# A change to a kernel

A Trainium2 kernel in raw Bass. Each change is traced through the code before it is run; then its result is given, and at the end why.

## The inputs

From the reference program:

~~~python
D_MODEL = 1024
BATCH = 1
SEQ = 512
DEPTH = 1
HEAD_DIM = 64
D_MIX = D_MODEL
D_CONV = D_MIX // 2
D_ATTN = D_MIX - D_CONV
N_HEADS = D_ATTN // HEAD_DIM
CONV_WIDTH = 3
DILATED_BRANCHES = ((128, 1), (512, 4), (2048, 16))
BLOCK = 128
D_FF = ((-(-8 * D_MODEL // 3) + 255) // 256) * 256
D_IN = 3 * D_CONV + 3 * D_ATTN
EPS = 1e-6
SSM_WIDTH = D_MODEL // 2
SSM_GROUP = 16
SSM_GROUPS = SSM_WIDTH // SSM_GROUP
SSM_STATE = 64
SSM_CHUNK_MAX = 512
DT_MIN = 1e-3
DT_MAX = 1e-1
ATTN_HEADS = 8
ATTN_WIDTH = ATTN_HEADS * HEAD_DIM
IDX_HEADS = 8
IDX_DIM = 64
IDX_SCALE = (IDX_HEADS * IDX_DIM) ** -0.5
TOPK_MAX = 256
Q_BLOCK = 128
RMS_EPS = 1e-6
IN_WIDTHS = (
    SSM_WIDTH,
    SSM_WIDTH,
    ATTN_WIDTH,
    HEAD_DIM,
    HEAD_DIM,
    ATTN_WIDTH,
    IDX_HEADS * IDX_DIM,
    IDX_DIM,
    IDX_HEADS,
    D_MODEL,
    D_MODEL,
)
IN_COLS = sum(IN_WIDTHS)
IN_SPLITS = tuple(int(s) for s in np.cumsum(IN_WIDTHS)[:-1])
_drawn_inputs = setup_inputs
def setup_inputs(seed=0):
    out = dict(first_inputs(seed))
    for name, value in second_inputs(seed + 1).items():
        if name != "x":
            out[name + "_2"] = value
    return out
def setup_inputs(seed=0):
    import zlib
    import numpy as np
    out = dict(_drawn_inputs(seed))
    spreads = {}
    factors = {'norm_g_2': 8.0,
     'b_mod_2': 8.0,
     'a_re_2': 64.0,
     'a_im_2': 64.0,
     'b_re_2': 64.0,
     'b_im_2': 64.0,
     'c_re_2': 64.0,
     'c_im_2': 64.0,
     'log_dt_2': 64.0,
     'b_glu_2': 57.596}
    for name, (base, spread) in spreads.items():
        noise = np.random.default_rng([zlib.crc32(name.encode()), seed]).standard_normal(out[name].shape)
        drawn = base * np.exp(spread * noise) if base else spread * noise
        out[name] = __import__('jax').numpy.asarray(drawn.astype(out[name].dtype))
    for name, factor in factors.items():
        out[name] = (out[name] * factor).astype(out[name].dtype)
    return out
~~~

## The kernel

This version passes the check below. Parts that the changes do not touch are left out, as marked.

~~~python
import concourse.bass as bass
from concourse import mybir
from contextlib import ExitStack
import numpy as np
F32 = mybir.dt.float32
F32R = mybir.dt.float32r
I32 = mybir.dt.int32
ALU = mybir.AluOpType
ACT = mybir.ActivationFunctionType
AX = mybir.AxisListType
P = 128
S = 512
TB = S // P
D = 1024
KD = D // P
HALF = D // 2
KH = HALF // P
HD = 64
NPAIR = 4
FF = ((-(-8 * D // 3) + 255) // 256) * 256
KF = FF // P
# ... lines 22 to 29 left out
LEVELS = 9
# ... lines 31 to 36 left out
N_WO = N_MIX + 24
N_FF = N_WO + KD
N_DN = N_FF + 2 * KF
N_KV = N_DN + KF
N_IX = N_KV + 2
N_S5 = N_IX + 2 * NPAIR
N_AT = N_S5 + 24
N_AB = N_AT + 8
N_O2 = N_AB + 8
N_END = N_O2 + KD
GATE, ZA, XA = (0, 1, 3, 4), 2, 5
CB = [0, 128, 384, 768, 1280]
OFF = [0, 512, 896, 1152, 1280]
V_GMIX, V_CONV, V_GCONV, V_GATT, V_GFFN, V_C, V_NG, V_BMOD, V_BGLU, V_DSK, V_FG, V_GQ, V_GK = \
    0, 8, 20, 24, 28, 36, 44, 52, 76, 84, 88, 96, 97
NV1 = 98
W_ARE, W_AIM, W_LDT = 0, 16, 32
NV2 = 48
C_ID, C_DG, C_BD, C_M1, C_END = 0, 128, 256, 384, 896
def constants():
# ... lines 57 to 62 left out
    bd = (i // HD == j // HD) * 1.0
    return np.concatenate([np.eye(P), dg, bd, m1], 1).astype(np.float32)
def gfree_count(n):
    return n // 2 - (KF // 2 if n >= N_KV else 0)
class Steps:
    def __init__(self, eng, sem):
        self.eng, self.sem, self.base, self.k, self.i, self.per = eng, sem, 0, 0, None, 0
    def mark(self, ins):
        ins.then_inc(self.sem, 1)
        self.k += 1
        return self.k
    def need(self, k=None):
        k = self.k if k is None else k
        self.eng.wait_ge(self.sem, self.base + k if self.i is None else self.i * self.per + (self.base + k))
    def enter(self, i, per):
        self.base, self.k, self.i, self.per = self.base + self.k, 0, i, per
    def leave(self, times):
        assert self.k == self.per, ("steps in the loop's body", self.k)
        self.base, self.k, self.i = self.base + self.per * times, 0, None
def program(nc, io):
# ... lines 83 to 87 left out
    with ExitStack() as ctx:
# ... lines 89 to 96 left out
        def sem(name):
            return ctx.enter_context(nc.semaphore(name))
        PB = [ctx.enter_context(nc.psum_tensor(f"bank{b}", [P, S], F32)) for b in range(8)]
# ... lines 100 to 107 left out
        vec, svec = at("vec", [P, NV1]), at("svec", [P, NV2])
        ones = at("ones", [P, P])
        epst = at("epst", [P, 1])
        csil, mod, gs = at("csil", [P, KD]), at("mod", [P, 3 * KD]), at("gs", [P, KD])
# ... lines 112 to 131 left out
        nt1, nt2 = at("nt1", [P, S], F32, A0 + 4096), at("nt2", [P, S], F32, A0 + 6144)
# ... lines 133 to 149 left out
        qn, kn = at("qn", [P, S], F32, B0 + 20480), at("kn", [P, S], F32, B0 + 22528)
# ... lines 151 to 156 left out
        ss1 = at("ss1", [P, S], F32, B0 + 38912)
# ... lines 158 to 169 left out
        pw = at("pw", [P, 2, LEVELS, NCH], F32, B0 + 43008)
        vt2 = at("vt2", [P, TB, HD], F32, B0 + 43008)
        wtok = at("wtok", [P, TB, 8], F32, B0 + 44032)
        assert B0 + 44160 <= nc.sbuf_usable_end
        x_in = [sem(f"x_in{t}") for t in range(TB)]
        cst_in, mask_in, glu_full, vec_in, vecp_in, svec_in, s5_in, out_done = (
            sem(n) for n in ("cst_in", "mask_in", "glu_full", "vec_in", "vecp_in", "svec_in", "s5_in", "out_done"))
        w_full = [sem(f"w_full{s}") for s in range(2)]
        hi_done, lo_done = sem("hi_done"), sem("lo_done")
        slot_used = sem("slot_used")
        gfree = [sem(f"gfree{s}") for s in range(2)]
        m_full = [sem(f"m_full{s}") for s in range(2)]
        m_used = sem("m_used")
        vstep, astep, pstep = sem("vstep"), sem("astep"), sem("pstep")
        pe_pre, vec_cp, init_v, init_p = (sem(n) for n in ("pe_pre", "vec_cp", "init_v", "init_p"))
        r0d, xt_mm, xt_done, sq0_rdy, sq0_used, h1f, h1h, h1_done, vec_rdy, s5_cv = (
            sem(n) for n in ("r0d", "xt_mm", "xt_done", "sq0_rdy", "sq0_used", "h1f", "h1h", "h1_done", "vec_rdy",
                             "s5_cv"))
        ss_mm, ss_rd, rs_rdy, qn_rdy = (sem(n) for n in ("ss_mm", "ss_rd", "rs_rdy", "qn_rdy"))
        vtr, vt_done, ych = sem("vtr"), sem("vt_done"), sem("ych")
        sc_ready, sc_free, nm, ex, pn = (sem(n) for n in ("sc_ready", "sc_free", "nm", "ex", "pn"))
        tr_mm, t_free, pv, o_free, yo_rdy = (sem(n) for n in ("tr_mm", "t_free", "pv", "o_free", "yo_rdy"))
        ssum, ssm, rr, nt_done = (sem(n) for n in ("ssum", "ssm", "rr", "nt_done"))
# ... lines 193 to 198 stand in the diff
        kdup, bd_rdy, s5_tr, s5_ev, bb_rdy, rot_rdy = (
            sem(n) for n in ("kdup", "bd_rdy", "s5_tr", "s5_ev", "bb_rdy", "rot_rdy"))
        kv_tr, kv_ev, ix_ready, relu_rdy, r_used = (sem(n) for n in ("kv_tr", "kv_ev", "ix_ready", "relu_rdy", "r_used"))
        xa_rdy, bu_done, bu_free, h_rdy, y_mm, y_free, yg_rdy, ya_h, ya_done = (
            sem(n) for n in ("xa_rdy", "bu_done", "bu_free", "h_rdy", "y_mm", "y_free", "yg_rdy", "ya_h", "ya_done"))
        e_full = [sem(f"e_full{s}") for s in range(2)]
        e_used = sem("e_used")
        th_rdy, y2h, y2_done, ybh, yb_done = (
            sem(n) for n in ("th_rdy", "y2h", "y2_done", "ybh", "yb_done"))
        mg_rdy, mgh, mg_done = sem("mg_rdy"), sem("mgh"), sem("mg_done")
        x3_rdy, xf_rdy, xf_tr, ot_done, r_fin = (sem(n) for n in ("x3_rdy", "xf_rdy", "xf_tr", "ot_done", "r_fin"))
        fin = [sem(f"fin{t}") for t in range(TB)]
# ... lines 211 to 213 left out
        class Slot:
            def __init__(self, first, j=0, per=0, i=0):
                c = first + j
                self.par = c % 2
                self.n = c + per * i if isinstance(i, int) else i * per + c
                self.half = c // 2 + per // 2 * i if isinstance(i, int) else i * (per // 2) + c // 2
                self.gf = self.half - (KF // 2 if c >= N_KV else 0)
            def next(self, k=2):
                s = Slot(0)
                s.par, s.n, s.half, s.gf = self.par, self.n + k, self.half + k // 2, self.gf + k // 2
                return s
        def settled(eng):
            eng.nop(nofuse=True)
        def freed(eng, s):
            eng.wait_ge(gfree[s.par], s.gf + 1)
# ... lines 229 to 304 left out
        def _(pool):
# ... lines 306 to 309 left out
            for r, v in ((V_GQ, g_q), (V_GK, g_k)):
                for e in range(2):
                    pool.dma_start(row1[r:r + 1, e * HD:(e + 1) * HD], v).then_inc(vecp_in, 16)
# ... lines 313 to 348 left out
            pool.wait_ge(slot_used, N_DN + KF)
# ... lines 350 to 390 left out
        def _(pe):
            mm = nc.tensor.matmul
# ... lines 393 to 405 left out
            def project(s, m=P):
                together([(s, m)])
            def together(slots, each=None):
                for s, m in slots:
                    wait(pe, gfree[s.par], s.gf)
                    pe.wait_ge(lo_done, s.n + 1)
                for k in range(KD):
                    if each is not None:
                        pe.wait_ge(each, k + 1)
                    for s, m in slots:
                        o, a, b = PB[s.par][0:m, :], wH[s.par][:, k * P:k * P + m], wL[s.par][:, k * P:k * P + m]
                        mm(o, a, hH[:, k, :], start=(k == 0), stop=False)
                        mm(o, a, hL[:, k, :], start=False, stop=False)
                        ins = mm(o, b, hH[:, k, :], start=False, stop=(k == KD - 1))
                        if k == KD - 1:
                            ins.then_inc(slot_used, 1)
# ... lines 422 to 446 left out
            for s in (y_mm, y_mm, ix_ready, xf_tr):
                pe.nop().then_inc(s, 1)
# ... lines 449 to 460 left out
            for k in range(KD):
                pe.wait_ge(sq0_rdy, k + 1)
                mm(PB[0][:], ones[:], (sqx, a32)[k % 2][:], start=(k == 0), stop=(k == KD - 1),
# ... lines 464 to 468 left out
            def qkv(first, i):
                for j in range(3):
                    project(Slot(first, j, 6, i))
            def head_sums(a, ks):
                freed(pe, ks)
                pe.wait_ge(sc_free, a * 8 + 4)
                for e, sq in enumerate((sqq, sqk)):
                    mm(SB[e][:], bdones, sq[:], start=True, stop=True).then_inc(ss_mm, 1)
            def mix(i, last):
                for j in range(3):
                    project(Slot(3, j, 6, i))
# ... lines 480 to 483 left out
                scores(i, qn, kn)
                if not last:
                    qkv(6, i)
                if last:
                    for s in range(2):
                        pe.wait_ge(gfree[s], Slot(N_WO, s).gf)
                        out_half(Slot(N_WO, s), 0)
                pe.wait_ge(vt_done, i + 1)
                attend(i, vtok, lambda hh: slice(HD * hh, HD * hh + HD))
                if not last:
                    head_sums(i + 1, Slot(7, 0, 6, i))
            def out_half(sl, half):
                pe.wait_ge(lo_done, sl.n + 1)
                o = PB[sl.par + 2 * half]
                for k in range(half * KH, half * KH + KH):
# ... lines 499 to 501 left out
                    mm(o[:], blk(wH[sl.par], k), mixH[:, k, :], start=a, stop=False)
                    mm(o[:], blk(wH[sl.par], k), mixL[:, k, :], start=False, stop=False)
                    ins = mm(o[:], blk(wL[sl.par], k), mixH[:, k, :], start=False, stop=z)
                if half:
                    ins.then_inc(slot_used, 1)
            together([(Slot(0), P), (Slot(1), P)], h1_done)
            project(Slot(2))
            freed(pe, Slot(0, 2))
            head_sums(0, Slot(1))
            with pe.Fori(0, NPAIR - 1) as i:
                mix(i, False)
            mix(NPAIR - 1, True)
            pe.wait_ge(ssum, 1)
            mm(PB[4][:], ones[:], ssc[:], start=True, stop=True).then_inc(ssm, 1)
            pe.wait_ge(ssum, 2)
            mm(PB[5][:], ones[:], ssa[:], start=True, stop=True).then_inc(ssm, 1)
            for s in range(2):
                out_half(Slot(N_WO, s), 1)
            with pe.Fori(1, KD // 2) as i:
                for s in range(2):
                    sl = Slot(N_WO, s, 2, i)
# ... lines 523 to 538 stand in the diff
                    pe.wait_ge(lo_done, sl.n + 1)
                    kf = i * 2 + s
                    rh, rl = (t[:, bass.ds(kf, 1), :].rearrange("p k t -> p (k t)") if not isinstance(i, int)
                              else t[:, kf, :] for t in (aH, aL))
                    if first:
                        pe.wait_ge(a_done, kf + 1)
                    for d in (range(KD) if not first or s else (2, 3, 4, 5, 6, 7, 0, 1)):
# ... lines 546 to 551 stand in the diff
                        if z and d < KD - 1:
                            ins.then_inc(dn_done, 1)
                    ins.then_inc(slot_used, 1)
            down(0, True, False)
            with pe.Fori(1, KF // 2 - 1) as i:
                down(i, False, False)
            down(KF // 2 - 1, False, True)
            for d in range(KD):
                pe.wait_ge(sq2_rdy, d + 1)
                mm(PB[0][:], ones[:], (sqx, a32)[d % 2][:], start=(d == 0), stop=(d == KD - 1),
# ... lines 562 to 565 left out
            together([(Slot(N_KV, 0), P), (Slot(N_KV, 1), NKI)], h2_done)
# ... lines 567 to 576 left out
            with pe.Fori(0, NPAIR) as i:
                project(Slot(N_IX, 0, 2, i))
                project(Slot(N_IX, 1, 2, i))
                freed(pe, Slot(N_IX, 0, 2, i))
                for hh in range(2):
                    r = slice(HD * hh, HD * hh + HD)
                    for b in range(1, TB):
                        u = 3 * hh + b - 1
                        pe.wait_ge(relu_rdy, i * 6 + (u + 1))
                        mm(SB[u % 2][:, 0:P * (b + 1)], qn[r, blkc(b)], k2[r, 0:P * (b + 1)],
                           start=True, stop=True).then_inc(ix_ready, 1)
            project(Slot(N_S5))
# ... lines 589 to 591 left out
            def y_out(j, c):
                pe.wait_ge(h_rdy, j * 4 + (c + 2))
                if c == 0:
                    pe.wait_ge(y_free, j + 1)
                    mm(OB[:], dgS[:], xaS[:], start=True, stop=False, skip_group_check=True)
                for e, h in enumerate(((hr0, hr1)[c % 2], (hi0, hi1)[c % 2])):
                    ins = mm(OB[:], cpS[:, c, e, :], h[:], start=False, stop=(c == 3 and e == 1), skip_group_check=True)
# ... lines 599 to 610 left out
            def s5(j, last):
# ... lines 612 to 620 left out
                if not last:
                    project(Slot(N_S5 + 1, XA, 6, j))
                    b_in(j + 1, 0)
                else:
                    project(Slot(N_AT))
                y_out(j, 3)
            b_in(0, 0)
            with pe.Fori(0, KH - 1) as j:
                s5(j, False)
            s5(KH - 1, True)
            freed(pe, Slot(N_AT))
            pe.wait_ge(bu_free, NCH + 2)
            pe.wait_ge(y_free, KH + 1)
            scores(NPAIR, qn, kn)
# ... lines 635 to 638 left out
            def att(i, last):
                sl = Slot(N_AT + 1, 0, 2, i)
                pe.wait_ge(gfree[1], sl.gf)
                products(sl, [(2 * k + e, yaH[:, k, :], yaL[:, k, :], PB[1 + 2 * e][:], k == 0, k == KH - 1)
                              for e in range(2) for k in range(KH)])
                if not last:
                    project(Slot(N_AT + 1, 1, 2, i))
                else:
                    pe.wait_ge(gfree[0], Slot(N_AB).gf)
# ... lines 648 to 651 left out
                attend(i + NPAIR, vt2, lambda hh: slice(0, HD))
                if not last:
                    freed(pe, Slot(N_AT + 1, 1, 2, i))
                    scores(i + (NPAIR + 1), qn, kn)
            with pe.Fori(0, NPAIR - 1) as i:
# ... lines 657 to 660 left out
            pe.wait_ge(gfree[1], Slot(N_AB, 1).gf)
            pe.wait_ge(yb_done, KH)
            products(Slot(N_AB, 1), ab_terms(1, 0, range(KH)) + ab_terms(1, 1, range(KH)))
            with pe.Fori(1, KD // 2) as i:
                for s in range(2):
                    sl = Slot(N_AB, s, 2, i)
                    pe.wait_ge(gfree[s], sl.gf)
                    products(sl, ab_terms(s, 0, range(KH)) + ab_terms(s, 1, range(KH)))
            def to_tokens(i):
                for s in range(2):
# ... lines 671 to 677 stand in the diff
                project(Slot(N_O2, 3, 2, i))
            to_tokens(KD // 2 - 1)
            pe.wait_ge(ssum, 4)
            for t in range(TB):
                ins = mm(PB[4][:, t:t + 1], gr[:, blkc(t)], ones[:, 0:1], start=True, stop=True)
            ins.then_inc(ssm, 1)
        @block.scalar
        def _(act):
            A = nc.scalar.activation
            def copy(o, i_, scale=1.0):
                return A(o, i_, ACT.Copy, scale=scale)
            def split_hi(s):
                act.wait_ge(w_full[s.par], s.half * 16 + 16)
                wait(act, slot_used, s.n - 1)
                copy(wH[s.par][:], raw[s.par][:]).then_inc(hi_done, 1)
            def used(s):
                act.wait_ge(slot_used, s.n + 1)
            def rsqrt(o, ps, scale, k, done):
                act.wait_ge(ssm, k)
# ... lines 697 to 707 left out
            for v, r, n in [(g_mix, V_GMIX, 8), (g_conv_out, V_GCONV, 4), (g_attn_out, V_GATT, 4), (g_ffn, V_GFFN, 8),
                            (c_2, V_C, 8), (norm_g_2, V_NG, 8), (b_mod_2, V_BMOD, 24), (b_glu_2, V_BGLU, 8),
                            (d_skip_2, V_DSK, 4)]:
                act.dma_start(row1[r:r + n, :], v.rearrange("a (n p) -> (a n) p", p=P)).then_inc(vec_in, 16)
            load_set(6)
            for k in range(KD):
                act.wait_ge(xt_done, k + 1)
# ... lines 715 to 727 stand in the diff
            act.wait_ge(vec_rdy, 1)
            A(csil[:], vec[:, V_C:V_C + KD], ACT.Silu).then_inc(trig_a, 1)
            act.wait_ge(trig_r, 1)
            A(sp[:, 6:8, :], sp[:, 4:6, :], ACT.Sin).then_inc(trig_a, 1)
            def qkv(first, i, a):
# ... lines 733 to 735 left out
                for sl, dst, sq in ((s[0], qraw, sqq), (s[1], kraw, sqk)):
                    used(sl)
                    copy(dst[:], PB[sl.par][:])
                    A(sq[:], PB[sl.par][:], ACT.Square).then_inc(gfree[sl.par], 1)
                    split_hi(sl.next())
                used(s[2])
                wait(act, vtr, a)
                copy(vT[:], PB[s[2].par][:]).then_inc(gfree[s[2].par], 1)
            def head_rsqrt(a):
                for e, r in enumerate((rq, rk)):
                    act.wait_ge(ss_mm, a * 2 + (e + 1))
                    A(r[:], SB[e][:], ACT.Ln, bias=epst[:, 0:1], scale=1.0 / HD).then_inc(ss_rd, 1)
# ... lines 748 to 757 left out
            def p_evac(a):
                for hh in range(2):
                    for kb in range(TB):
                        act.wait_ge(tr_mm, a * 8 + (4 * hh + kb + 1))
                        n = S - P * kb
                        copy(pT[:, hh, OFF[kb]:OFF[kb + 1]], TBANK[kb][:, 0:n]).then_inc(t_free, 1)
            def mix(i, last):
                head_rsqrt(i)
                u, gc, gb = (Slot(3, j, 6, i) for j in range(3))
                used(u)
                if not (isinstance(i, int) and i == 0):
                    wait(act, ych, i + 1)
                copy(u_s[:], PB[u.par][:]).then_inc(gfree[u.par], 1)
                split_hi(u.next())
                used(gc)
                split_hi(gc.next())
                used(gb)
                split_hi(gb.next())
                freed(act, gb)
                A(sqc[:], yc[:], ACT.Square)
                A(dyn(mixH, i), yc[:], ACT.Identity, scale=vec[:, bass.ds(i + V_GCONV, 1)]).then_inc(ych, 1)
                act.wait_ge(vtr, i + 1)
                copy(vtok[:].rearrange("p b n -> p (b n)"), PB[3][:]).then_inc(vt_done, 1)
# ... lines 781 to 789 left out
                A(dyn(mixH, i + KH), OB[:], ACT.Identity, scale=vec[:, bass.ds(i + V_GATT, 1)]).then_inc(o_free, 1)
            def dyn(t, k):
                return t[:, k, :] if isinstance(k, int) else t[:, bass.ds(k, 1), :].rearrange("p k t -> p (k t)")
            for s, n in ((t_free, 4), (ych, 1), (y_free, 1), (o_free, 1)):
                for _ in range(n):
                    act.nop().then_inc(s, 1)
# ... lines 796 to 803 left out
            with act.Fori(0, KD // 2) as i:
                for s in range(2):
# ... lines 806 to 810 left out
                    A(dyn(hH, d), dyn(xT, d), ACT.Identity, scale=vec[:, bass.ds(d + V_GFFN, 1)]).then_inc(x1h, 1)
            rsqrt(r1[:], PB[4][:], 1.0 / D, 3, rr)
            with act.Fori(0, KF) as i:
# ... lines 814 to 821 left out
                copy(dyn(aH, i), a32[:]).then_inc(ah_rdy, 1)
# ... lines 823 to 834 left out
            for d in range(KD):
                act.wait_ge(h2f, d + 1)
                A(hH[:, d, :], (sg, a32)[d % 2][:], ACT.Identity, bias=mod[:, d:d + 1]).then_inc(h2h, 1)
# ... lines 838 to 840 left out
            copy(kvraw[:], PB[0][:]).then_inc(gfree[0], 1)
            split_hi(kv.next())
            used(ki)
            copy(kiraw[0:NKI, :], PB[1][0:NKI, :]).then_inc(gfree[1], 1)
            split_hi(ki.next())
            for e in range(2):
                act.wait_ge(s5_tr, e + 3)
                copy(bbT[:, e].rearrange("p k n -> p (k n)"), PB[6 + e][:]).then_inc(s5_ev, 1)
            act.wait_ge(kv_tr, 1)
            copy(vt2[:], PB[3][:].rearrange("p (b n) -> p b n", b=TB)[:, :, HD:2 * HD]).then_inc(kv_ev, 1)
            act.wait_ge(kv_tr, 2)
            copy(wtok[:], PB[2][:].rearrange("p (b n) -> p b n", b=TB)[:, :, HD:HD + 8]).then_inc(kv_ev, 1)
            act.nop().then_inc(relu_rdy, 1)
            act.nop().then_inc(relu_rdy, 1)
            with act.Fori(0, NPAIR) as i:
                q, z = Slot(N_IX, 0, 2, i), Slot(N_IX, 1, 2, i)
                used(q)
                wait(act, ix_ready, i * 6 + 1)
                copy(qn[:], PB[0][:]).then_inc(gfree[0], 1)
                split_hi(q.next())
                used(z)
# ... lines 862 to 868 left out
                A(dyn(szb, i), PB[1][:], ACT.Silu).then_inc(gfree[1], 1)
                split_hi(z.next())
            xa = Slot(N_S5)
            used(xa)
            copy(xaS[:], PB[xa.par][:]).then_inc(xa_rdy, 1)
            act.wait_ge(xa_rdy, 1)
            act.nop().then_inc(gfree[xa.par], 1)
            split_hi(xa.next())
            def s5(j, last):
                for c in range(4):
                    s = Slot(N_S5 + 1, GATE[c], 6, j)
                    used(s)
                    A(dyn((tga, tgb)[c % 2], j * 2 + c // 2), PB[s.par][:], ACT.Tanh, scale=0.5).then_inc(gfree[s.par], 1)
                    if last and c == 3:
                        act.wait_ge(glu_full, 16)
                    split_hi(s.next())
                    if c == 1:
                        s = Slot(N_S5 + 1, ZA, 6, j)
                        used(s)
                        A(dyn(sza, j), PB[s.par][:], ACT.Silu).then_inc(gfree[s.par], 1)
                        split_hi(s.next())
                if not last:
                    s = Slot(N_S5 + 1, XA, 6, j)
                    used(s)
                    copy(xaS[:], PB[s.par][:]).then_inc(xa_rdy, 1)
                    act.wait_ge(xa_rdy, j + 2)
                    act.nop().then_inc(gfree[s.par], 1)
                    split_hi(s.next())
                act.wait_ge(y_mm, j * 4 + 6)
                wait(act, ya_done, j + 1)
                A(yg[:], OB[:], ACT.Gelu_apprx_tanh).then_inc(y_free, 1)
                act.wait_ge(y_free, j + 2)
                copy(dyn(yaH, j), yg[:]).then_inc(ya_h, 1)
            with act.Fori(0, KH - 1) as j:
                s5(j, False)
            s5(KH - 1, True)
            load_set(0)
            q = Slot(N_AT)
            used(q)
            copy(qn[:], PB[0][:], HD ** -0.5).then_inc(gfree[0], 1)
            split_hi(q.next())
            def att(i, last):
                softmax(i + NPAIR)
                s = Slot(N_AT + 1, 0, 2, i)
                used(s)
                if not last:
                    act.wait_ge(glu_full, i * 16 + 32)
                split_hi(s.next())
                A(thg[:], PB[3][:], ACT.Tanh, bias=hbg[:, bass.ds(i, 1)], scale=0.5).then_inc(th_rdy, 1)
                freed(act, s)
                copy(dyn(y2H, i), dyn(sza, i), 0.5).then_inc(y2h, 1)
                if not last:
                    s = Slot(N_AT + 1, 1, 2, i)
                    used(s)
                    copy(qn[:], PB[0][:], HD ** -0.5).then_inc(gfree[0], 1)
                p_evac(i + NPAIR)
                if not last:
                    split_hi(s.next())
                act.wait_ge(o_free, i + (NPAIR + 1) + 1)
                copy(dyn(ybH, i), dyn(szb, i)).then_inc(ybh, 1)
            with act.Fori(0, NPAIR - 1) as i:
                att(i, False)
            att(NPAIR - 1, True)
            with act.Fori(0, KD // 2) as i:
                for s in range(2):
                    sl = Slot(N_AB, s, 2, i)
                    used(sl)
                    split_hi(sl.next())
                for e in range(2):
                    act.wait_ge(mg_rdy, i * 2 + (e + 1))
                    copy(dyn(hH, i * 2 + e), dyn(tga, i * 2 + e), 0.5).then_inc(mgh, 1)
            def out2(i, last):
                for s in range(2):
                    sl, d = Slot(N_O2, s, 2, i), i * 2 + s
                    if not last:
                        used(sl)
                        split_hi(sl.next())
# ... lines 946 to 948 left out
                    A((t3, t4)[s][:], dyn(xT, d), ACT.Identity, scale=vec[:, bass.ds(d + V_FG, 1)]).then_inc(xf_rdy, 1)
            with act.Fori(0, KD // 2 - 1) as i:
# ... lines 951 to 953 left out
            act.wait_ge(ssm, 4)
# ... lines 955 to 962 left out
        def _(dve):
            v = nc.vector
            TT, TS, STT = v.tensor_tensor, v.tensor_scalar, v.scalar_tensor_tensor
# ... lines 966 to 972 left out
            def split_lo(s):
                dve.wait_ge(hi_done, s.n + 1)
                TT(wL[s.par][:], raw[s.par][:], wH[s.par][:].bitcast(F32), SU).then_inc(lo_done, 1)
            def used(s):
                dve.wait_ge(slot_used, s.n + 1)
# ... lines 978 to 986 left out
            for s, n in ((sc_free, 4), (m_used, 3), (r_used, 3), (bu_free, 2), (e_used, 2), (h_rdy, 1), (ot_done, 1), (ya_done, 1)):
                for _ in range(n):
                    dve.nop().then_inc(s, 1)
# ... lines 990 to 1007 left out
            def exp(dst, src):
                z, n, r, p = par(8), par(9), par(10), par(11)
                seq(lambda: TS(z, src, -87.0, 88.0, ALU.max, ALU.min),
                    lambda: TS(n, z, 1.4426950408889634, MAGIC, MU, AD),
                    lambda: TS(n, n, MAGIC, None, SU),
                    lambda: STT(r, n, -LN2H, z, MU, AD),
                    lambda: STT(r, n, -LN2L, r, MU, AD),
                    lambda: TS(p, r, 1 / 5040, None, MU))
                for c in (1 / 720, 1 / 120, 1 / 24, 1 / 6, 1 / 2, 1.0):
                    seq(lambda: STT(p, p, c, r, AD, MU))
                seq(lambda: TS(n, n, 127.0, None, AD),
                    lambda: v.tensor_copy(spi[:], n),
                    lambda: TS(spi[:], spi[:], 23, None, ALU.logical_shift_left),
                    lambda: STT(dst, p, 1.0, spi[:].bitcast(F32), AD, MU))
# ... lines 1022 to 1026 left out
            seq(lambda: TT(th, aim, par(0), MU),
                lambda: TS(n, th, 1 / TWO_PI, MAGIC, MU, AD),
                lambda: TS(n, n, MAGIC, None, SU),
                lambda: STT(th, n, -C1, th, MU, AD),
                lambda: STT(th, n, -C2, th, MU, AD),
                lambda: STT(th, n, -C3, th, MU, AD),
# ... lines 1033 to 1040 left out
                dve.wait_ge(xt_mm, k + 1)
                v.tensor_copy(xT[:, k, :], PB[k][:]).then_inc(xt_done, 1)
            dve.wait_ge(pe_pre, 2)
            mark(v.tensor_copy(vec[:], PB[1][:, 0:NV1]))
            need()
# ... lines 1046 to 1051 stand in the diff
                dve.wait_ge(h1h, k + 1)
                TT(hL[:, k, :], (sg, a32)[k % 2][:], hH[:, k, :].bitcast(F32), SU).then_inc(h1_done, 1)
            for k in range(KD):
                wait(dve, h1_done, k - 1)
                STT((sg, a32)[k % 2][:], xT[:, k, :], vec[:, V_GMIX + k:V_GMIX + k + 1], r1[:], MU, MU).then_inc(h1f, 1)
# ... lines 1057 to 1063 stand in the diff
                dve.wait_ge(rs_rdy, a * 2 + 2)
                STT(kn[:], kraw[:], vec[:, V_GK:V_GK + 1], rk[:], MU, MU).then_inc(qn_rdy, 1)
            def score_max(a, masks):
                for hh in range(2):
                    for b in range(TB):
# ... lines 1069 to 1084 left out
            def mod_rows(i, ms):
                for m in ms:
                    dve.wait_ge(m_full[m % 2], i * 48 + 16 * (m // 2 + 1))
                    wait(dve, m_used, i * 6 + m + 1)
                    o = macc[:, (m % 3) * D:(m % 3 + 1) * D]
                    STT(o, mraw[m % 2][:], col(csil, i * 2 + m // 3), o, MU, AD).then_inc(m_used, 1)
            def mix(i, last):
                qk_norm(i)
                u, gc, gb = (Slot(3, j, 6, i) for j in range(3))
                split_lo(u.next())
                used(gc)
# ... lines 1096 to 1098 left out
                TS(cv[:], cuP[:, 2:S + 2], col(vec, i + (V_CONV + 8)), None, MU).then_inc(gfree[gc.par], 1)
                split_lo(gc.next())
                freed(dve, gc)
                mark(STT(cv[:], cuP[:, 1:S + 1], col(vec, i + (V_CONV + 4)), cv[:], MU, AD))
                need()
                mark(STT(cv[:], cuP[:, 0:S], col(vec, i + V_CONV), cv[:], MU, AD))
                used(gb)
                need()
                wait(dve, ych, i + 1)
                TT(yc[:], PB[gb.par][:], cv[:], MU).then_inc(gfree[gb.par], 1)
                score_max(i, [mask1[:, S - P * (b + 1):S] for b in range(TB)])
                split_lo(gb.next())
                dve.wait_ge(ych, i + 2)
                mark(TT(ssc[:], ssc[:], sqc[:], AD))
                mark(STT(dyn(mixL, i), yc[:], col(vec, i + V_GCONV), dyn(mixH, i).bitcast(F32), MU, SU))
                if last:
                    need()
                    dve.nop().then_inc(cv_split, 1)
                mod_rows(i, range(0, 2))
                normalise(i)
                if not last:
                    split_lo(Slot(3, 3, 6, i).next())
                    mod_rows(i, range(2, 4))
                    split_lo(Slot(3, 4, 6, i).next())
                    mod_rows(i, range(4, 6))
                    split_lo(Slot(3, 5, 6, i).next())
                dve.wait_ge(o_free, i + 2)
                mark(TT(ssa[:], ssa[:], sqa[:], AD))
                mark(STT(dyn(mixL, i + KH), yo[:], col(vec, i + V_GATT), dyn(mixH, i + KH).bitcast(F32), MU, SU))
            dve.wait_ge(init_p, 1)
            dve.wait_ge(mask_in, 16)
            for j in range(3):
                split_lo(Slot(0, j).next())
            with dve.Fori(0, NPAIR - 1) as i:
                st.enter(i, MIX_STEPS)
                mix(i, False)
                st.leave(NPAIR - 1)
            mix(NPAIR - 1, True)
# ... lines 1137 to 1143 stand in the diff
            need(newton(ra[:], PB[5][:], 1.0 / HALF, nt1[:], nt2[:]))
            with dve.Fori(0, KD // 2) as i:
                st.enter(i, 8)
                for s in range(2):
                    sl, d = Slot(N_WO, s, 2, i), i * 2 + s
                    used(sl)
                    mark(TT(wo1[:], PB[s][:], rc[:], MU))
                    TT(wo2[:], PB[2 + s][:], ra[:], MU).then_inc(gfree[s], 1)
                    split_lo(sl.next())
# ... lines 1153 to 1157 left out
                    dve.wait_ge(x1h, d + 1)
                    mark(TT(ss1[:], ss1[:], sqx[:], AD))
                    STT(dyn(hL, d), dyn(xT, d), col(vec, d + V_GFFN), dyn(hH, d).bitcast(F32), MU, SU).then_inc(x1l, 1)
                    need()
                    mark(v.memset(m8[:, 0, 0:1], 0.0))
# ... lines 1163 to 1172 stand in the diff
                g_, u_ = Slot(N_FF, 0, 2, i), Slot(N_FF, 1, 2, i)
                used(g_)
                TT(gt[:], PB[0][:], r1[:], MU).then_inc(gfree[0], 1)
                split_lo(g_.next())
                used(u_)
                TT(ut[:], PB[1][:], r1[:], MU).then_inc(gfree[1], 1)
                split_lo(u_.next())
# ... lines 1180 to 1186 left out
            def decay():
                seq(lambda: TT(par(12), are, par(0), MU))
                exp(par(1), par(12))
            def gains_1():
# ... lines 1191 to 1198 left out
            def gains_2():
# ... lines 1200 to 1206 left out
            def powers(k0, k1):
                if k0 == 0:
                    mark(v.tensor_copy(pw[:, 0, 0, :], cs))
                    mark(v.tensor_copy(pw[:, 1, 0, :], sn))
                for k in range(k0, k1):
                    c, s = pw[:, 0, k, :], pw[:, 1, k, :]
                    need()
                    mark(TT(par(9), c, s, SU))
                    mark(TT(par(10), c, s, AD))
                    need()
# ... lines 1217 to 1223 stand in the diff
            need()
# ... lines 1225 to 1230 stand in the diff
            for d in range(KD):
                if d < KD - 1:
                    dve.wait_ge(dn_done, d + 1)
                else:
                    dve.wait_ge(slot_used, N_DN + KF)
# ... lines 1236 to 1240 left out
            def h2_low(d):
                dve.wait_ge(h2h, d + 1)
                STT(hL[:, d, :], (sg, a32)[d % 2][:], mod[:, d:d + 1], hH[:, d, :].bitcast(F32), AD, SU
                    ).then_inc(h2_done, 1)
            for d in range(KD):
                wait(dve, h2_done, d - 1)
                STT((sg, a32)[d % 2][:], xT[:, d, :], gs[:, d:d + 1], r1[:], MU, MU).then_inc(h2f, 1)
# ... lines 1248 to 1260 left out
            for g2 in range(2):
                r = slice(HD * g2, HD * g2 + HD)
# ... lines 1263 to 1265 left out
            for k, (raw_, dst) in enumerate(((kvraw, kn), (kiraw, k2))):
                freed(dve, Slot(N_KV, k))
                v.tensor_copy(dst[0:HD, :], raw_[0:HD, :])
                v.tensor_copy(dst[HD:P, :], raw_[0:HD, :]).then_inc(kdup, 1)
                split_lo(Slot(N_KV, k).next())
            for e in range(2):
                dve.wait_ge(s5_tr, 1 + e)
                for g2 in range(2):
                    src = PB[4 + e][0:HD, :].rearrange("n (s g q) -> n s g q", g=2, q=GP)[:, :, g2, :]
                    ins = TS(cTt[HD * g2:HD * g2 + HD, e, :, GP * g2:GP * g2 + GP], src, (1.0, -1.0)[e], None, MU)
# ... lines 1276 to 1307 left out
            def gelu_low(j):
                dve.wait_ge(ya_h, j + 1)
                STT(dyn(yaL, j), yg[:], 1.0, dyn(yaH, j).bitcast(F32), MU, SU).then_inc(ya_done, 1)
# ... lines 1311 to 1362 left out
            def att(i, last):
# ... lines 1364 to 1370 left out
                STT(dyn(sza, i), thg[:], 1.0, dyn(sza, i), AD, MU).then_inc(gfree[1], 1)
                dve.wait_ge(y2h, i + 1)
                STT(dyn(y2L, i), dyn(sza, i), 0.5, dyn(y2H, i).bitcast(F32), MU, SU).then_inc(y2_done, 1)
# ... lines 1374 to 1380 left out
                STT(dyn(ybL, i), dyn(szb, i), 1.0, dyn(ybH, i).bitcast(F32), MU, SU).then_inc(yb_done, 1)
# ... lines 1382 to 1386 left out
            with dve.Fori(0, KD // 2) as i:
                st.enter(i, 3)
                for s, tg in enumerate((tga, tgb)):
# ... lines 1390 to 1392 left out
                    STT(dyn(tg, i * 2 + 1), dyn(tg, i * 2 + 1), 1.0, AB[s][1][:], AD, MU).then_inc(gfree[s], 1)
# ... lines 1394 to 1399 left out
                for e in range(2):
                    d = i * 2 + e
                    dve.wait_ge(mgh, d + 1)
                    STT(dyn(hL, d), dyn(tga, d), 0.5, dyn(hH, d).bitcast(F32), MU, SU).then_inc(mg_done, 1)
# ... lines 1404 to 1407 left out
            def residual(i, j, last=False):
                sl, d, s = Slot(N_O2, j, 2, i), i * 2 + j, j % 2
                used(sl)
                STT(dyn(xT, d), PB[s][:], col(mod, d + 2 * KD), dyn(xT, d), MU, AD).then_inc(x3_rdy, 1)
                if not last:
                    dve.wait_ge(x3_rdy, d + 1)
                    v.memset(m8[:, 1, 0:1], 0.0).then_inc(gfree[s], 1)
# ... lines 1415 to 1436 left out
            v.memset(m8[:, 0, 0:1], 0.0).then_inc(ssum, 1)
# ... lines 1438 to 1440 left out
            dve.nop().then_inc(r_fin, 1)
# ... lines 1442 to 1459 left out
~~~

## The check

Each version is built for the chip and then run in the instruction-level simulator with its race detector on. The run must end, and the outputs must be finite and agree with the reference within bounds. A version can fail by a data race, a semaphore race, a deadlock, NaN or inf, wrong values, a read of memory that it has not written, or a refusal by the build. The simulator fills memory that was never written with NaN and refuses most reads of bytes that still belong to an earlier tile.

## Change 1, to the kernel above

~~~diff
--- before.py
+++ after.py
@@ -193,6 +193,7 @@
         x1_rdy, x1h, x1l = sem("x1_rdy"), sem("x1h"), sem("x1l")
         sg_rdy, a32_rdy, ah_rdy, a_done, dn_done = (sem(n) for n in ("sg_rdy", "a32_rdy", "ah_rdy", "a_done", "dn_done"))
         mod_mm, pw_rdy, e_out = sem("mod_mm"), sem("pw_rdy"), sem("e_out")
+        mod_cp = sem("mod_cp")
         cv_split = sem("cv_split")
         sq2_rdy, sq2_used, h2f, h2h, h2_done = (sem(n) for n in ("sq2_rdy", "sq2_used", "h2f", "h2h", "h2_done"))
         trig_a, trig_r = sem("trig_a"), sem("trig_r")
@@ -523,16 +524,17 @@
                     pe.wait_ge(gfree[s], sl.gf)
                     out_half(sl, 0)
                     out_half(sl, 1)
+            together([(Slot(N_FF), P)], x1l)
+            pe.wait_ge(ssum, 3)
+            mm(PB[4][:], ones[:], ss1[:], start=True, stop=True).then_inc(ssm, 1)
+            project(Slot(N_FF, 1))
+            with pe.Fori(1, KF) as i:
+                for s in range(2):
+                    project(Slot(N_FF, s, 2, i))
             pe.wait_ge(m_used, 6 * NPAIR + 3)
             for c in range(3 * KD):
                 ins = mm(PB[6][:, c:c + 1], macc[:, blkc(c)], ones[:, 0:1], start=True, stop=True)
             ins.then_inc(mod_mm, 1)
-            together([(Slot(N_FF), P), (Slot(N_FF, 1), P)], x1l)
-            pe.wait_ge(ssum, 3)
-            mm(PB[4][:], ones[:], ss1[:], start=True, stop=True).then_inc(ssm, 1)
-            with pe.Fori(1, KF) as i:
-                for s in range(2):
-                    project(Slot(N_FF, s, 2, i))
             def down(i, first, last):
                 for s in range(2):
                     sl = Slot(N_DN, s, 2, i)
@@ -546,6 +548,8 @@
                         a, z = first and s == 0, last and s == 1
                         if a and d == 0:
                             pe.wait_ge(a_done, KF)
+                        if a and d == 6:
+                            pe.wait_ge(mod_cp, 1)
                         mm(PB[d][:], blk(wH[s], d), rh, start=a, stop=False, skip_group_check=True)
                         mm(PB[d][:], blk(wH[s], d), rl, start=False, stop=False, skip_group_check=True)
                         ins = mm(PB[d][:], blk(wL[s], d), rh, start=False, stop=z, skip_group_check=True)
@@ -671,7 +675,8 @@
                     pe.wait_ge(xf_rdy, i * 2 + (s + 1))
                     wait(pe, ot_done, i * 2 + 1)
                     transposes(TBANK[s], [(t3, t4)[s][:, blkc(b)] for b in range(TB)]).then_inc(xf_tr, 1)
-            together([(Slot(N_O2, 0), P), (Slot(N_O2, 1), P)], mg_done)
+            together([(Slot(N_O2), P)], mg_done)
+            project(Slot(N_O2, 1))
             with pe.Fori(0, KD // 2 - 1) as i:
                 project(Slot(N_O2, 2, 2, i))
                 to_tokens(i)
@@ -715,13 +720,13 @@
                 wait(act, sq0_used, k - 1)
                 A((sqx, a32)[k % 2][:], xT[:, k, :], ACT.Square).then_inc(sq0_rdy, 1)
             split_hi(Slot(0))
+            split_hi(Slot(1))
             act.wait_ge(init_v, 1)
             act.wait_ge(sq0_used, KD)
             A(r1[:], PB[0][:], ACT.Ln, bias=epst[:, 0:1], scale=1.0 / D).then_inc(astep, 1)
             a_n[0] += 1
             act.wait_ge(astep, a_n[0])
             A(r1[:], r1[:], ACT.Exp, scale=-0.5).then_inc(rr, 1)
-            split_hi(Slot(1))
             for k in range(KD):
                 act.wait_ge(h1f, k + 1)
                 copy(hH[:, k, :], (sg, a32)[k % 2][:]).then_inc(h1h, 1)
@@ -1046,6 +1051,7 @@
             mark(TS(hbg[:], vec[:, V_BGLU + KH:V_BGLU + 2 * KH], 0.5, None, MU))
             TS(vec[:, V_GQ:V_GQ + 1], vec[:, V_GQ:V_GQ + 1], HD ** -0.5, None, MU).then_inc(vec_rdy, 1)
             split_lo(Slot(0))
+            split_lo(Slot(1))
             dve.wait_ge(rr, 1)
             need(newton(r1[:], PB[0][:], 1.0 / D, gt[:], ut[:]))
             def h1_low(k):
@@ -1057,7 +1063,6 @@
                 if k:
                     h1_low(k - 1)
             h1_low(KD - 1)
-            split_lo(Slot(1))
             def qk_norm(a):
                 dve.wait_ge(rs_rdy, a * 2 + 1)
                 STT(qn[:], qraw[:], vec[:, V_GQ:V_GQ + 1], rq[:], MU, MU)
@@ -1137,7 +1142,6 @@
             need()
             v.memset(ss1[:], 0.0).then_inc(ssum, 1)
             v.memset(nt1[:], 0.0).then_inc(ssum, 1)
-            mod_rows(NPAIR - 1, range(2, 6))
             dve.wait_ge(rr, 2)
             need(newton(rc[:], PB[4][:], 1.0 / HALF, nt1[:], nt2[:]))
             dve.wait_ge(rr, 3)
@@ -1163,10 +1167,6 @@
                 st.leave(KD // 2)
             need()
             v.memset(m8[:, 0, 0:1], 0.0).then_inc(ssum, 1)
-            dve.wait_ge(mod_mm, 1)
-            mark(TT(mod[:], PB[6][:, 0:3 * KD], vec[:, V_BMOD:V_BMOD + 3 * KD], AD))
-            need()
-            mark(STT(gs[:], mod[:, KD:2 * KD], 1.0, vec[:, V_NG:V_NG + KD], AD, MU))
             dve.wait_ge(rr, 4)
             need(newton(r1[:], PB[4][:], 1.0 / D, gt[:], ut[:]))
             def gate(i):
@@ -1217,7 +1217,8 @@
                     mark(STT(pw[:, 1, k + 1, :], c, 2.0, s, MU, MU))
                     mark(TT(pw[:, 0, k + 1, :], par(9), par(10), MU))
             dve.wait_ge(trig_a, 2)
-            pieces = (decay, gains_1, gains_2, lambda: powers(0, 4), lambda: powers(4, LEVELS - 1))
+            pieces = (decay, gains_1, gains_2, lambda: powers(0, 4), lambda: powers(4, LEVELS - 1),
+                      lambda: mod_rows(NPAIR - 1, (2, 3)), lambda: mod_rows(NPAIR - 1, (4, 5)))
             for i, piece in enumerate(pieces):
                 gate(i)
                 piece()
@@ -1225,6 +1226,11 @@
             v.tensor_copy(par(17), par(9)).then_inc(pw_rdy, 1)
             with dve.Fori(len(pieces), KF) as i:
                 gate(i)
+            dve.wait_ge(mod_mm, 1)
+            mark(TT(mod[:], PB[6][:, 0:3 * KD], vec[:, V_BMOD:V_BMOD + 3 * KD], AD))
+            need()
+            dve.nop().then_inc(mod_cp, 1)
+            mark(STT(gs[:], mod[:, KD:2 * KD], 1.0, vec[:, V_NG:V_NG + KD], AD, MU))
             with dve.Fori(0, KF // 2) as i:
                 for s in range(2):
                     split_lo(Slot(N_DN, s, 2, i).next())
~~~

### Trace

1. The diff, in order.
   - New semaphore `mod_cp`.
   - PE: `together` for `N_FF` is reduced to one slot. The `PB[4]` sum for `ssm` moves between the two first projections. The 24 `mod` matmuls into `PB[6]` move from before the FFN to after its loop.
   - PE `down`: a new wait on `mod_cp` before the first write of bank 6.
   - PE: `together` for `N_O2` is reduced to one slot, then `project(Slot(N_O2, 1))`.
   - ACT: `split_hi(Slot(1))` moves ahead of the `r1` work. DVE: `split_lo(Slot(1))` moves ahead of `wait_ge(rr, 1)`.
   - DVE: `mod_rows(NPAIR - 1, range(2, 6))` leaves its old place and becomes two entries in `pieces`. The `mod` and `gs` block moves after the gate loop, with a nop that increments `mod_cp`.

2. Does the early split of slot 1 close a cycle? ACT issues `split_hi(Slot(1))`, which waits `w_full[1] >= 16` and `slot_used` against 0. Neither needs a DVE instruction placed after the DVE's split. DVE waits `hi_done >= 2`. ACT reaches that before `wait_ge(init_v, 1)` and before `rr`, so DVE's later `rr` wait is also served. Among the printed waits there is no cycle. `wH[1]` and `wL[1]` are read first by `together` over slots 0 and 1, which waits `lo_done >= 2`. DVE still issues slot 0 and then slot 1, so the counts keep their meaning.

3. The first FFN projections. `together([(Slot(N_FF), P)], x1l)` waits `x1l` 1 to 8, so all of `hH` and `hL` exist when `project(Slot(N_FF, 1))` reads them without `each`. The old `together` waited for both slots' `lo_done` before any FFN matmul, so slot `N_FF+1` was already obtainable without `slot_used` of `N_FF`. It remains so. `slot_used` rises for `N_FF` first, then `N_FF+1`, as before. `PB[4]` is written after `ssum >= 3`, which DVE gives after the output loop, past its `newton(rc[:], PB[4][:], ...)`. It then feeds `ssm` 3, ACT's `rsqrt` and `rr` 4. DVE waits `rr` 4 before gate 0. No part of that chain needs the projection of slot `N_FF+1`.

4. Bank 6 while the FFN runs. The FFN projections write banks 0 and 1, and the sum writes bank 4. KF is 2816 / 128 = 22, so slots `N_FF` to `N_FF+43` are finished in issue order before the mod matmuls. Each of the 24 writes one column with start and stop set, and nothing accumulates. The Trainium skill's PSUM page says such a start clears the written-bits of the bank, not its data, so earlier columns keep their values. The last matmul increments `mod_mm`; the TensorE page says matmuls complete in program order, so that increment covers all 24.

5. Can PE's `wait_ge(m_used, 27)` be met? Three nops give 3. Four pair trips at six rows each give 24, provided the last trip's rows 2 to 5 are still issued. `mix(3, True)` issues rows 0 and 1, leaving 3 + 18 + 2 = 23. Piece 5, after gate 5, does rows 2 and 3 (25). Piece 6, after gate 6, does rows 4 and 5 (27). Gates 0 to 6 need only FFN slots issued before the mod matmuls, so PE does not block them.

6. The counts inside the moved rows. For i=3, m=2, the wait is `m_full[0] >= 144 + 32 = 176` and `m_used >= 21`. For m=3 they are `m_full[1] >= 176` and 22. For m=4 and 5 they are 192, with 23 and 24. `m % 3` selects accumulators 2, 0, 1, 2. Before row m the total is 18 + m + 3, and the wait of 18 + m + 1 covers row m-3, the last writer of the same third. `csil` columns are 6 for m=2 and 7 for m=3 to 5, as before.

7. Who loads `mraw`? The load of rows 4 and 5 reuses the two raw buffers, so presumably follows `m_used` for rows 2 and 3, now inside the gates. Could the loading queue then hold back FFN weights or parameters that gates 0 to 5 need? The issuing lines fall in 229 to 304 or 313 to 348 and are left out, so this cannot be closed. No printed line puts a weight load behind a modulation load.

8. Memory under the longer lifetime. `macc` is 3 × 1024 × 4 = 12288 bytes, and must now survive until after gate 21. Previously DVE waited `mod_mm` before gate 0, so even an alias with `aH` or `aL` (22 × 512 × 4 = 45056 bytes each) would have been protected. That protection has gone. `mraw` likewise outlives `rc`, `ra` and the output loop. The addresses are in the omitted lines 112 to 169. The printed placements (`nt1`, `nt2`, `qn`, `kn`, `ss1`, `pw`, `vt2`, `wtok` among them) do not name `macc` or `mraw`. This stays open and no overlap is shown.

9. Piece indices. `pieces` has 7 entries, so gates 0 to 6 run unrolled and the loop runs 7 to 21, totalling 22. The loop had no `st.enter`, so `gate` cannot carry marks there, and the step counts stay constant across it. `mod_rows` marks nothing. `need()` after the pieces still covers the last marks of `powers` before `par(17)` reads `par(9)`.

10. The moved copy of `mod`. DVE waits `mod_mm >= 1`, reads `PB[6][:, 0:24]`, marks, and `need()` waits for that completion. Is the nop's increment a false completion signal? The skill's PSUM page warns that a trailing nop alone is not one, but here the wait on `vstep` precedes it, so the copy has finished. The TT has one PSUM input and one SBUF input, which is legal. `gs` is marked, and reads `mod` after the `need()`.

11. Bank 6 in `down(0, True, False)`. For s=0 the order is 2, 3, 4, 5, 6, 7, 0, 1. At d=6, `a` is true and PE waits `mod_cp`. For s=1 and later trips the writes follow in PE order. Banks 2 to 5 written earlier do not meet DVE's read of bank 6. Banks 0 and 1 still wait for `a_done >= 22`.

12. Does that new wait deadlock? DVE reaches `mod_cp` after 22 gates and `mod_mm`. PE issued all FFN slots and the mod matmuls before `down`. The first two `N_DN` splits come from the last gate's `split_lo(g_.next())` and `split_lo(u_.next())`, both before the `mod` block. The later splits in the `KF // 2` loop follow the block and need `slot_used` from `down`, which is released by then. The chain runs one way.

13. Consumers of `mod` and `gs`. `gs[:, d:d+1]` is read in the h2 loop, and ACT's `bias=mod[:, d:d + 1]` follows `h2f` from DVE. `mod` was completed before `mod_cp`, so that is ordered. `gs` needs a later `need()`; the line forming the third `r1` lies in the omitted 1236 to 1240. The earlier pattern `need(newton(r1...))` would cover it, but the exact line is not visible.

14. The `N_O2` split. The first slot waits `mg_done` 1 to 8, so the second reads complete `hH` and `hL`. `project` waits `gfree[1]` and `lo_done`, both of which the old `together` obtained before any `N_O2` matmul. `slot_used` order is kept. DVE's `residual` on bank 0 can overlap PE on bank 1, two different banks.

15. Weighing. Every printed wait and count closes. The riskiest new access is PE's write of bank 6 at d=6 against DVE's copy of `mod`; `pe.wait_ge(mod_cp, 1)`, behind `need()`, closes it. What remains are the unseen placement of `macc` and `mraw` and the unseen queue of the modulation loads (a hang). Neither is shown by a printed line. The forecast is a pass, with an overlap of `macc` or `mraw` as the main alternative.

Verdict before the run: it passes the check (chance of passing: 68 in 100).

### Result

The version failed with a data race.

~~~text
RaceCondition: Single-core race (core 0)
WRITE(nt1_104) without proper synchronization with prior op WRITE(nt1_104) which is DVE instruction #270, but this WRITE is only synchronized with DVE instructions through #269.
Prior Instruction I-4811 : DVE Memset out=[dt.float32@nt1_104_set:[[512, 128], [1, 512]]] mode=Const constant=0  update:S[ssum]++1
Current Instruction I-4813 : DVE TensorScalarPtr wait:S[rr]>=2 out=[dt.float32@nt1_104_set:[[512, 128], [1, 512]]] in=[dt.float32@bank4_set:[[512, 128], [1, 512]], 0.001953125, 0.000001] op0=AluOpType.mult reverse0=False op1=AluOpType.add reverse1=False apply_transpose=False is_tensor_scalar_addr=False is_scalar_tensor_tensor=False is_tensor_tensor_scan=False negate_second_output=False  update:S[vstep]++1
~~~

## Why change 1 failed

Another version passed the same check. Against the failing version (the hunks that bear on the fault; 5 others are left out):

~~~diff
--- before.py
+++ after.py
@@ -514,7 +515,6 @@
             mix(NPAIR - 1, True)
             pe.wait_ge(ssum, 1)
             mm(PB[4][:], ones[:], ssc[:], start=True, stop=True).then_inc(ssm, 1)
-            pe.wait_ge(ssum, 2)
             mm(PB[5][:], ones[:], ssa[:], start=True, stop=True).then_inc(ssm, 1)
             for s in range(2):
                 out_half(Slot(N_WO, s), 1)
@@ -525,16 +525,19 @@
                     out_half(sl, 0)
                     out_half(sl, 1)
             together([(Slot(N_FF), P)], x1l)
-            pe.wait_ge(ssum, 3)
+            pe.wait_ge(ssum, 2)
             mm(PB[4][:], ones[:], ss1[:], start=True, stop=True).then_inc(ssm, 1)
             project(Slot(N_FF, 1))
-            with pe.Fori(1, KF) as i:
+            with pe.Fori(1, MOD_AT) as i:
                 for s in range(2):
                     project(Slot(N_FF, s, 2, i))
             pe.wait_ge(m_used, 6 * NPAIR + 3)
             for c in range(3 * KD):
                 ins = mm(PB[6][:, c:c + 1], macc[:, blkc(c)], ones[:, 0:1], start=True, stop=True)
             ins.then_inc(mod_mm, 1)
+            with pe.Fori(MOD_AT, KF) as i:
+                for s in range(2):
+                    project(Slot(N_FF, s, 2, i))
             def down(i, first, last):
                 for s in range(2):
                     sl = Slot(N_DN, s, 2, i)
@@ -682,7 +685,7 @@
                 to_tokens(i)
                 project(Slot(N_O2, 3, 2, i))
             to_tokens(KD // 2 - 1)
-            pe.wait_ge(ssum, 4)
+            pe.wait_ge(ssum, 3)
             for t in range(TB):
                 ins = mm(PB[4][:, t:t + 1], gr[:, blkc(t)], ones[:, 0:1], start=True, stop=True)
             ins.then_inc(ssm, 1)
@@ -1141,7 +1145,6 @@
             mix(NPAIR - 1, True)
             need()
             v.memset(ss1[:], 0.0).then_inc(ssum, 1)
-            v.memset(nt1[:], 0.0).then_inc(ssum, 1)
             dve.wait_ge(rr, 2)
             need(newton(rc[:], PB[4][:], 1.0 / HALF, nt1[:], nt2[:]))
             dve.wait_ge(rr, 3)
~~~

The message names the pair. DVE's `v.memset(nt1[:], 0.0).then_inc(ssum, 1)` is #270. The later write is the first instruction of `newton(rc[:], PB[4][:], 1.0 / HALF, nt1[:], nt2[:])`, behind `dve.wait_ge(rr, 2)`.

`rr` 2 descends from the `ss1` memset, #269: `ssum` 1, PE's sum into `PB[4]`, `ssm`, ACT, `rr`. The `nt1` memset raises `ssum` to 2, which PE awaits only before `PB[5]`, so it feeds `rr` 3. At `rr` 2 DVE is therefore known complete only through #269.

Before the change, `mod_rows(NPAIR - 1, range(2, 6))` stood between. Its row m=5 waits for `m_used` 18 + 5 + 1 = 24. The nops give 3, three trips give 18, and rows 0 and 1 give 2, which is 23. So 24 needs row 2, issued after the memset. That wait ordered the memset; the change took it away.

The repair deletes the memset and PE's `pe.wait_ge(ssum, 2)`, and lowers PE's later `ssum` waits from 3 and 4 to 2 and 3. `ssum` 1 also covers `ssa`, since `need()` precedes the `ss1` memset. This is a cure. The deciding rule, that a DVE overwrite needs the earlier DVE write known complete, comes from the message. The Trainium skill's VectorE page measures same-engine read-after-write, not write-after-write, so harm on a chip is unclear (not run).

The trace in hindsight. Step 1 noted that `mod_rows(NPAIR - 1, range(2, 6))` "leaves its old place", but no step examined that place. Steps 5 and 6 recounted its waits only at the new site, and step 6 even wrote the 24 that had ordered the `nt1` memset. Step 15's "Every printed wait and count closes" assumed that a removed block leaves no duty behind.

The printed lines sufficed to raise the suspicion: two memsets with `ssum` 1 and 2, then `dve.wait_ge(rr, 2)`, then `newton` given `nt1[:]`, whose body is left out. PE's `wait_ge(ssum, 2)` stands after the `PB[4]` matmul, so `rr` 2 cannot cover the second memset.

The open doubts of steps 7 and 8, the load queue and the placement of `macc` and `mraw`, were not the fault that the message names; that does not clear them. No printed hunk of the passing version moves these rows away from gates 5 and 6 (5 hunks are left out), and the check reported neither on it. It does end `macc`'s use earlier, with the matmul batch placed at `MOD_AT` (its value is not printed) instead of after the whole FFN loop. The other steps' counts stand.

To carry over. When a block with semaphore waits is moved away, list which earlier writes of the same engine its waits had proved complete, and recheck the next overwrite left behind, including scratch passed as an argument, against the exact increment its remaining wait descends from.
